# A change to a kernel

A Trainium2 kernel in raw Bass. Each change is traced through the code before it is run; then its result is given, and at the end why.

## The inputs

From the reference program:

~~~python
D_MODEL = 1024
BATCH = 1
SEQ = 256
DEPTH = 2
D_FF = 2816
N_EVEN = (DEPTH + 1) // 2
N_ODD = DEPTH // 2
N_ADA = 9
EPS = 1e-6
NEG_INF = -1e30
Q_BLOCK = 128
CONV_WIDTH = 512
CONV_GROUPS = 8
CONV_TAPS = 3
MLA_HEADS = 8
MLA_NOPE = 64
MLA_ROPE = 32
MLA_V = 64
Q_LORA = 256
KV_LORA = 128
ROPE_THETA = 10000.0
HY_IN = 3 * CONV_WIDTH + Q_LORA + KV_LORA + MLA_ROPE
HY_MIX = CONV_WIDTH + MLA_HEADS * MLA_V
NSA_HEADS = 16
NSA_KV_HEADS = 2
NSA_GROUP = NSA_HEADS // NSA_KV_HEADS
NSA_DK = 64
CMP_BLOCK = 32
CMP_STRIDE = 16
CMP_HID = 128
SLC_BLOCK = 64
N_SEL = 8
WINDOW = 512
FORCE_SCORE = 1e4
NSA_KV_W = 2 * NSA_KV_HEADS * NSA_DK
NSA_IN = NSA_HEADS * NSA_DK + 3 * NSA_KV_W + 3 * NSA_HEADS
HEAD_DIM = 64
MEM_DIM = D_MODEL // 4
MEM_HEADS = MEM_DIM // HEAD_DIM
MEM_LEN = 256
FOX_DIM = D_MODEL - MEM_DIM
FOX_HEADS = FOX_DIM // HEAD_DIM
CONV_DIM = D_MODEL - MEM_DIM
CONV_WIDTH_2 = 31
D_FF_2 = ((8 * D_MODEL // 3 + 127) // 128) * 128
N_EXPERTS = 8
TOP_K = 2
DEPTH_3 = 1
def setup_inputs(seed=0):
    out = dict(first_inputs(seed))
    for name, value in second_inputs(seed + 1).items():
        if name != "x":
            out[name + "_2"] = value
    for name, value in third_inputs(seed + 2).items():
        if name != "x":
            out[name + "_3"] = value
    return out
def setup_inputs(seed=0):
    import zlib
    import numpy as np
    out = dict(_drawn_inputs(seed))
    spreads = {}
    factors = {'hy_q_norm': 7.921,
     'hy_kv_norm': 8.0,
     'nsa_cmp_pe': 3.291,
     'nsa_gate_b': 6.179,
     'norm_mix_2': 4.004,
     'norm_mem_2': 8.0,
     'g_mq_2': 8.0,
     'g_mk_2': 8.0,
     'fox_g_q_2': 5.473,
     'fox_g_k_2': 4.301,
     'conv_b_in_2': 5.188,
     'conv_ln_g_2': 2.843,
     'conv_ln_b_2': 3.45,
     'q_norm_g_3': 5.06,
     'k_norm_g_3': 4.608,
     'norm_xattn_g_3': 6.756,
     'norm_mem_g_3': 4.302,
     'xq_norm_g_3': 7.039,
     'xk_norm_g_3': 6.845,
     'conv_b_3': 36.603,
     'norm_ffn_g_3': 3.67}
    for name, (base, spread) in spreads.items():
        noise = np.random.default_rng([zlib.crc32(name.encode()), seed]).standard_normal(out[name].shape)
        drawn = base * np.exp(spread * noise) if base else spread * noise
        out[name] = __import__('jax').numpy.asarray(drawn.astype(out[name].dtype))
    for name, factor in factors.items():
        out[name] = (out[name] * factor).astype(out[name].dtype)
    return out
~~~

## The kernel

This version passes the check below. Parts that the changes do not touch are left out, as marked.

~~~python
from contextlib import ExitStack
import numpy as np
import concourse.bass as bass
from concourse import mybir
F32 = mybir.dt.float32
F32R = mybir.dt.float32r
BF16 = mybir.dt.bfloat16
I32 = mybir.dt.int32
ACT = mybir.ActivationFunctionType
ALU = mybir.AluOpType
AX = mybir.AxisListType.X
P = 128
# ... lines 13 to 15 left out
RING = 4
RAW = 3
CR = 1024
HB = 4
# ... lines 20 to 23 left out
def const_table():
    cols, at, n = [], {}, 0
# ... lines 26 to 34 left out
    put("iota", np.tile(np.arange(S), (P, 1)))
# ... lines 36 to 83 left out
    tt = np.arange(S)
# ... lines 85 to 89 left out
SMALL = [
# ... lines 91 to 99 left out
    ("conv_ln_b_2", (0,), "cols"), *[("conv_dw_2", (0, i), "cols") for i in range(31)],
    ("norm_mix_g_3", (0,), "cols"), ("pool_scale_3", (0,), "cols"), ("q_norm_g_3", (0,), "twice"),
    ("k_norm_g_3", (0,), "twice"), ("norm_xattn_g_3", (0,), "cols"), ("norm_mem_g_3", (0,), "cols"),
    ("xq_norm_g_3", (0,), "cols"), ("xk_norm_g_3", (0,), "cols"), ("norm_ffn_g_3", (0,), "cols"),
    *[("conv_w_3", (0, i), "cols") for i in range(3)], ("conv_b_3", (0,), "cols"),
]
WIDTH = {"c": 8, "ada_b": 72, "norm_g": 8, "final_g": 8, "hy_q_norm": 2, "hy_kv_norm": 1, "hy_conv_w": 4,
# ... lines 107 to 111 left out
def small_at():
    at, n = {}, 0
    for name, idx, _ in SMALL:
        at[(name,) + idx] = n
        n += WIDTH[name]
    return at, n
# ... lines 118 to 124 stand in the diff
        self.known, self.n, self.point, self.bank, self.specs, self.raws = known, {}, {}, {}, [], []
        self.place_of = {}
    def tick(self, sem, keys):
        self.n[sem] = self.n.get(sem, 0) + 1
        for k in keys:
            self.put(sem, k)
    def put(self, sem, key):
        v = self.n.get(sem, 0)
        assert self.point.setdefault((sem, key), v) == v, (sem, key)
    def at(self, sem, key):
        return 1 if self.known is None else self.known.point[(sem, key)]
    def chunk_at(self, key):
        return 0 if self.known is None else self.known.place_of[key]
    def raw_user(self, i):
        if self.known is None:
            return "dve"
        return [s for s in ("mm", "dve") if (s, ("raw", i)) in self.known.point][0]
# ... lines 142 to 145 left out
class Net:
    def __init__(self, nc, ctx, dram, out, count):
        self.nc, self.dram, self.out, self.count = nc, dram, out, count
        def sb(name, shape, dt=F32):
            return ctx.enter_context(nc.sbuf_tensor(name, shape, dt))
        _, self.cat, persist = const_table()
        self.persist = persist
        self.sat, ns = small_at()
        self.X = sb("X", [P, 8, S])
        self.ca = sb("ca", [P, 8])
        self.hh = sb("hh", [P, 8, S], F32R)
        self.hl = sb("hl", [P, 8, S], F32R)
        self.gain = sb("gain", [P, 2, 3, 8])
        self.g12 = sb("g12", [P, 8])
        self.hh2 = self.hh[:, :, :].rearrange("p (a b) c -> p a (b c)", a=2)
# ... lines 161 to 166 stand in the diff
        self.sm = sb("sm", [P, ns])
        self.ones = sb("ones", [P, P])
        self.identb = sb("identb", [P, P], BF16)
        self.warm = sb("warm", [P, P], F32R)
        self.maskb = sb("maskb", [P, P], BF16)
        self.mod = sb("mod", [P, 2, 72])
        self.gs = sb("gs", [P, 2, 512])
        self.gf = sb("gf", [P, 2, 512])
# ... lines 175 to 183 left out
        with nc.sbuf_tensor("AR", [P, 12288], F32R) as a:
            self.AR = a
        with nc.sbuf_tensor("AF", [P, 10240], F32) as a, nc.sbuf_tensor("T", [P, 8, S], F32) as t:
# ... lines 187 to 189 left out
        self.sem = {s: ctx.enter_context(nc.semaphore("s_" + s)) for s in SEMS}
        self.ident = self.C("ident")
        self.lay()
    def C(self, name):
        o, n = self.cat[name]
        return self.cst[:, o:o + n]
    def V(self, *key):
        o = self.sat[key]
        return self.sm[:, o:o + WIDTH[key[0]]]
# ... lines 199 to 205 left out
        free = self.AF.shape[1] - 8 * S
# ... lines 207 to 212 left out
        self.s_ml2, self.s_mh2 = ar.take(8, S), ar.take(8, S)
# ... lines 214 to 298 left out
        self.cols = [(qb, kb) for qb in range(2) for kb in range(len(blocks[qb]))]
# ... lines 300 to 309 left out
    def __init__(self, key, sh, at=0, **fns):
        self.key, self.sh, self.at, self.fns = key, sh, at, fns
# ... lines 312 to 317 left out
    for _ in steps:
# ... lines 319 to 324 left out
class Side:
    own = None
    def __init__(self, net, e):
        self.N, self.e, self.count = net, e, net.count
# ... lines 329 to 333 left out
    def wait_ge(self, sem, what):
        v = what if isinstance(what, int) else self.count.at(sem, what)
        if self.seen.get(sem, 0) < v:
            self.e.wait_ge(self.N.sem[sem], v)
            self.seen[sem] = v
    def up(self, *keys):
        self.count.tick(self.own, keys)
        return self.N.sem[self.own], 1
    def over(self, *keys):
        self.count.tick("o" + self.own, keys)
        return self.N.sem["o" + self.own], 1
# ... lines 345 to 348 left out
    def here(self):
        return self.count.n.get(self.own, 0)
    def mark(self, key):
        self.count.put(self.own, key)
    def ps(self, key):
        return self.N.banks[self.count.bank[key]]
    def fence(self):
        self.mark(("fence", self.fences))
        self.fences += 1
# ... lines 358 to 363 stand in the diff
        return self.row[key] % 4
    def take_rt(self, key):
        return self.rt.setdefault(key, len(self.rt))
    def need_mod(self, l, part):
        while self.adan < l * 18 + 2 * part + 2:
            self.ada(self.adan, 0)
            self.ada(self.adan, 1)
            self.ada_sums(self.adan)
            self.adan += 1
    def network(self):
        self.start()
        self.memory()
        for l in range(2):
            for j in range(2):
                key = ("ff", l, j)
                self.need_mod(l, 7 if j else 1)
                if (key, "n") != FIRST:
# ... lines 381 to 397 left out
FIRST = (("ff", 0, 0), "n")
HEAD = [(g, q) for d, p in ((2, 3), (1, 0)) for q in range(4) for g in (d, p)]
DIRECT = (3, 0)
# ... lines 401 to 403 left out
def gain_of(net, which):
    if which[0] == "mod":
        _, l, j = which
        return net.gain[:, l, j, :], net.mod[:, l, 24 * j:24 * j + 8]
    return net.V(*which[1:]), None
class Pe(Side):
    own = "mm"
    def mm(self, out, l, r, start, stop, skip=False):
        if skip:
            return self.e.matmul(out, l, r, start=start, stop=stop, skip_group_check=True)
        return self.e.matmul(out, l, r, start=start, stop=stop)
    def mm3(self, out, lh, ll, rh, rl, start, stop, skip=False):
# ... lines 416 to 421 left out
    def take(self, key, bank=None):
# ... lines 423 to 425 left out
        before = self.held.get(bank)
        for sem in self.count.freed_by(before):
            self.wait_ge(sem, ("free", before))
        self.held[bank] = key
        self.count.bank[key] = bank
        return self.N.banks[bank]
    def chunk(self, spec):
        i = self.chunks
        self.chunks += 1
        if len(self.count.specs) <= i:
            self.count.specs.append(spec)
        self.wait_ge("lo", i + 1)
        b = i % HB
        return i, self.N.whi[:, b, :], self.N.wlo[:, b, :]
    def raw(self, spec):
# ... lines 441 to 454 stand in the diff
        self.take((key, "ss"))
        self.stat_part(key, tiles, range(n), inds)
    def stat_part(self, key, tiles, part, inds=None):
        n, b = len(tiles), self.ps((key, "ss"))
        for k in part:
            self.wait_ge("act", (key, "sq", k))
            for tb in range(2):
                l = tiles[k][:, tb * P:(tb + 1) * P]
                if key == "final":
                    self.wait_ge("dve", "g2")
                    i = self.mm(b[:, 2 * tb:2 * tb + 2], l, self.N.g2[:, k, :], k == 0 and tb == 0, k == n - 1, skip=True)
                elif inds is None:
                    i = self.mm(b[:, tb:tb + 1], l, self.N.ones[:, 0:1], k == 0 and tb == 0, k == n - 1, skip=True)
# ... lines 468 to 470 left out
        if part[-1] == n - 1:
# ... lines 472 to 478 left out
    def spread(self, key, bank=None, ready=("dve", "rstd")):
# ... lines 480 to 498 left out
    def heat(self, n):
        b = self.take(("heat", self.heats))
        self.heats += 1
        w = self.N.warm
        for _ in range(2 * n):
            self.mm(b[:, 0:S], w[:, :], w[:, :].unsqueeze(1).to_broadcast([P, 2, P]), True, True)
    def norm(self, key, X, which, n=8, T=None):
        T = self.N.T if T is None else T
        if key not in self.row:
# ... lines 508 to 514 left out
        N = self.N
# ... lines 516 to 525 left out
        N = self.N
# ... lines 527 to 533 left out
        N = self.N
# ... lines 535 to 545 left out
    def lin_steps(self, key, spec, h, nk=8, nj=2, off=0, chunk=None, hh=None, hl=None):
        N = self.N
        i, whi, wlo = chunk or self.chunk(spec)
        hh, hl = N.hh if hh is None else hh, N.hl if hl is None else hl
# ... lines 550 to 577 left out
    def lin(self, *a, **kw):
        for _ in self.lin_steps(*a, **kw):
            pass
    def nat_steps(self, key, spec, h, nk=8, wid=256, off=0, chunk=None, hh=None, hl=None):
        N = self.N
        i, whi, wlo = chunk or self.chunk(spec)
        hh, hl = N.hh if hh is None else hh, N.hl if hl is None else hl
# ... lines 585 to 599 left out
        for _ in self.nat_steps(*a, **kw):
# ... lines 601 to 603 left out
    def down_steps(self, key, f, nf, spec, hh, hl, ready, cuts=(3,)):
# ... lines 605 to 633 left out
        for _ in self.down_steps(*a):
            pass
    def out_steps(self, key, name, h, i, cuts=(3,)):
        return self.down_steps(key, i, 4, [(0, name, (0,), i * 256, 2, (0, 1024))], self.N.hh[:, 2 * i:2 * i + 2, :],
                               self.N.hl[:, 2 * i:2 * i + 2, :], lambda k: self.wait_ge("dve", (h, "h", 2 * i + k)), cuts)
    def out_proj(self, key, name, h, coef=None, parts=range(4)):
# ... lines 640 to 644 left out
    def ada(self, g, part):
# ... lines 646 to 649 left out
    def ada_sums(self, g):
        N = self.N
        b = self.take(("ada", g))
        self.wait_ge("dve", ("acc", g))
        for i in range(4):
            t = self.tr(b[:, i * P:(i + 1) * P], self.acc[:, g % 2, i * P:(i + 1) * P])
        t.then_inc(*self.up(("ada", g)))
    def ffn_specs(self, key):
# ... lines 658 to 665 left out
        _, l, j = key
# ... lines 667 to 669 left out
    def ffn(self, key, side, coef=None, conv=False):
        N = self.N
# ... lines 672 to 682 left out
        first = self.adan
# ... lines 684 to 701 left out
        N = self.N
# ... lines 703 to 763 left out
        for _ in fill or ():
            pass
        self.heads += len(seq)
    def to_T(self, key, nat, c0, n, h, k0, parts, bank=None):
# ... lines 768 to 776 left out
    def hybrid(self):
        N = self.N
# ... lines 779 to 796 left out
        cols = [h * 96 + d for h in range(8) for d in range(64)] + [h * 96 + 64 + d for h in range(8) for d in range(32)]
# ... lines 798 to 802 left out
        cols = [h * 128 + d for h in range(8) for d in range(64)]
# ... lines 804 to 806 left out
        for i, (x, n) in enumerate(((N.h_qr[:, 0, :], "qr"), (N.h_qr[:, 1, :], "qr"), (N.h_kv0[:, 1, :], "kv0"))):
            b = self.take(("hy", "rot", i))
            self.wait_ge("act", ("hy", n))
            self.mm(b[:, 0:S], N.C("rot32"), x, True, True).then_inc(*self.up(("hy", "rot", i)))
# ... lines 811 to 846 left out
    def nsa(self):
        N = self.N
# ... lines 849 to 854 left out
        def lin(n, i=0):
            if n == "q":
                return self.lin_steps(("nsa", n, i), [(0, name, (0,), 0, 8, (i * 256, 256))], "nsa")
            base = {"kc0": 1024, "kc1": 1152, "ks": 1280, "kw": 1536}[n]
            return self.lin_steps(("nsa", n), [(0, name, (0,), 0, 8, dup(base))], "nsa")
# ... lines 860 to 862 left out
        def hidden(kv, h, b):
# ... lines 864 to 870 left out
            t.then_inc(*self.up(("raw", r), *([("nsa", "hid", kv)] if h else [])))
# ... lines 872 to 886 left out
        def blocks():
# ... lines 888 to 894 left out
            t.then_inc(*self.up(("nsa", "cmp"), ("raw", i)))
# ... lines 896 to 985 left out
    def pair_stat(self, key):
        sq = self.N.gs[:, self.sq % 2, :]
        self.sq += 1
        self.stat(key, [sq[:, 0:S], sq[:, S:2 * S]], self.N.C("half"))
    def pair_rows(self, key):
        self.rows_of(key, 4)
    def pair_bcast(self, key):
        for k in range(2):
            self.bcast(key, self.N.C("ex")[:, k * P:(k + 1) * P], ("bc", k), k == 1)
    def direct(self, g, q):
        l, j = divmod(g, 18)
# ... lines 997 to 1011 stand in the diff
        self.wait_ge("dve", ("acc", g))
        for m in range(4):
            t = self.mm(b[:, m:m + 1], self.acc[:, g % 2, m * P:(m + 1) * P], N.ones[:, 0:1], True, True)
        t.then_inc(*self.up(("ada", g)))
    def memory(self):
# ... lines 1017 to 1039 stand in the diff
        next(nats[0])
        self.pair_rows("mk0")
        self.pair_stat("mk1")
# ... lines 1043 to 1048 left out
        self.mark(("stfree", self.row["mem"]))
        self.base, self.span = 4, 4
    def mem_heads(self, i, mq, mq2, mqkey):
        N = self.N
# ... lines 1053 to 1055 left out
        return Heads(("mem", i), MEM, at=12, q=lambda h: [mq2[h // 2] if h % 2 else mq[:, h // 2, :]],
                     k=lambda h: [N.m_mk[i][:, h // 2, :]],
                     v=lambda h, kb: N.m_mv[i][:, kb, h * 64:h * 64 + 64], ready=ready,
                     vready=lambda h: self.wait_ge("act", ("mem", i, "v", 1)))
    def fox(self):
        N = self.N
        self.fence()
        name = "fox_w_in_2"
        def lin(n, i):
            base = {"q": i * 256, "k": 768 + i * 256, "mq": 2316}[n]
            return self.lin_steps(("fox", n, i), [(0, name, (0,), 0, 8, (base, 256))], "fox")
# ... lines 1067 to 1090 left out
        self.mm(b[:, 12:24], N.C("tri_in"), N.x_lf[:, 1, :], False, True).then_inc(*self.up(("fox", "cs")))
# ... lines 1092 to 1136 left out
        def turned(i, bank=None):
            part = ("foxat", "nat", i) if i < 3 else (("mem", 0), "nat", 0)
# ... lines 1139 to 1155 left out
    def conv_layer(self):
        N = self.N
# ... lines 1158 to 1160 left out
        def lin(n, i):
            self.lin(("cv", n, i), [(0, name, (0,), 0, 8, ({"g": 768, "a": 0}[n] + i * 256, 256))], "cv")
# ... lines 1163 to 1187 left out
        for k, j in enumerate(CONV_ORDER):
            self.wait_ge(*(("dve", ("cv", "conv", j)) if j < 4 else ("act", ("cv", "conv", j))))
            for tb in range(2):
                t = self.mm(b[:, tb:tb + 1], N.c_acc[:, j, tb * P:(tb + 1) * P], N.ones[:, 0:1], k == 0 and tb == 0, k == 5,
                            skip=True)
# ... lines 1193 to 1207 left out
    def moe(self):
        N = self.N
# ... lines 1210 to 1219 left out
        t.then_inc(*self.up(("moe", "logits"), ("raw", i)))
# ... lines 1221 to 1234 left out
        self.mm(b[:, 8:16], N.C("tri_ex"), M[:, 1, :], False, True).then_inc(*self.up(("moe", "rank")))
# ... lines 1236 to 1240 left out
    def second(self, ex):
        N = self.N
        Sel, SelF = N.o_Sel, N.o_Sel.bitcast(F32)
        G = N.moes[:, 6, :].rearrange("p (t e) -> p t e", t=2)
# ... lines 1245 to 1295 left out
    def gather(self, ex):
        N = self.N
        Sel, SelF = N.e_Sel, N.e_Sel.bitcast(F32)
        G = N.moes[:, 6, :].rearrange("p (t e) -> p t e", t=2)
        for g in range(4):
            for lo, z in enumerate((N.hh2, N.hl2)):
# ... lines 1302 to 1308 left out
                t.then_inc(*self.up((ex, "ze", g, lo)))
# ... lines 1310 to 1318 left out
    def expert(self, ex):
        N = self.N
        SelT = N.e_SelT[ex % 4]
        nf = 14
        def up(ex, f):
            pair, zeh, zel = ex - ex % 2, N.e_zeh[:, ex % 2, :, :], N.e_zel[:, ex % 2, :, :]
            b = self.take((ex, "up", f))
            for h in range(2):
                i, whi, wlo = self.chunk([(256 * i, n, (0, ex), h * 512, 4, (f * 256, 256), 512)
                                          for i, n in enumerate(("moe_w_gate_2", "moe_w_up_2"))])
                self.count.place_of[(ex, f, h)] = i
                for k in range(4):
                    w, kk = slice(k * 512, (k + 1) * 512), 4 * h + k
                    self.wait_ge("act", (pair, "ze", kk // 2))
                    self.wait_ge("dve", (pair, "ze", kk // 2))
                    self.mm(b, zeh[:, kk, :], whi[:, w], kk == 0, False)
                    self.mm(b, zeh[:, kk, :], wlo[:, w], False, False)
                    t = self.mm(b, zel[:, kk, :], whi[:, w], False, kk == 7)
                t.then_inc(*self.up(("chunk", i), *([(ex, "up", f)] if h else []),
                                    *([(pair, "ze_end")] if h and f == nf - 1 and ex % 2 else [])))
        def turn(f):
            b = self.take((ex, "turn", f))
            self.wait_ge("dve", (ex, "gf", f))
# ... lines 1342 to 1385 left out
    def moba(self):
        N = self.N
# ... lines 1388 to 1392 left out
        def lin(n, i):
            base = {"q": 512, "k": 1024}[n] + i * 256
            return self.lin_steps(("moba", n, i), [(0, name, (0,), 0, 8, (base, 256))], "moba")
# ... lines 1396 to 1429 left out
        def mixed(g, raw):
            self.wait_ge("act", ("moba", "pooled", g))
            self.mm(self.ps(("moba", "pool", g))[:, S:2 * S], raw[1][:, g * P:(g + 1) * P], N.t_pool[:, g, :], True,
                    True).then_inc(*self.up(("moba", "mixed", g), *([("raw", raw[0])] if g == 3 else [])))
        def rest():
# ... lines 1435 to 1450 left out
            raw = self.raw([(g * P, "pool_w_3", (0, g), 0, 1, (0, 128)) for g in range(4)])
# ... lines 1452 to 1473 left out
        N = self.N
        self.fence()
        self.norm("mem3", N.a_xm, ("V", "norm_mem_g_3", 0))
        def lin(n, i):
            if n == "q":
                return self.lin_steps(("x3", n, i), [(0, "w_xq_3", (0,), 0, 8, (i * 256, 256))], "x3", hh=N.a_xh, hl=N.a_xl)
            return self.lin_steps(("x3", n, i), [(0, "w_xkv_3", (0,), 0, 8, (i * 256, 256))], "mem3")
# ... lines 1481 to 1553 left out
class Act(Side):
    own = "act"
    def act(self, out, in_, f, *keys, **kw):
        self.e.activation(out, in_, f, **kw).then_inc(*self.up(*keys))
    def split_to(self, i):
        N = self.N
        while self.splits <= min(i, len(self.count.specs) - 1):
            c = self.splits
            self.splits += 1
            self.wait_ge(f"land{c % RING}", 16 * (c // RING + 1))
# ... lines 1564 to 1569 stand in the diff
        self.split_to(self.chunks + HB - 1)
        self.chunks += 1
    def ready_x(self, k):
        if self.xn == 0:
            self.wait_ge("ld_x", 16)
        else:
            self.wait_ge("dve", ("x", self.xn, k))
    def start(self):
# ... lines 1578 to 1583 stand in the diff
    def tables(self):
# ... lines 1585 to 1592 stand in the diff
            if self.loaded:
                self.wait_ge("act", self.loaded)
            self.act(self.N.misc[:, 62:63], self.N.ones[:, 0:1], ACT.Sqrt)
# ... lines 1596 to 1601 left out
    def root(self, key, div, G=1, func=ACT.Sqrt):
        N = self.N
# ... lines 1604 to 1607 left out
        if func == ACT.Sqrt:
            self.act(st, self.ps((key, "ss"))[:, 0:2 * G], ACT.Sqrt, (key, "sqrt"), ("free", (key, "ss")),
                     scale=1.0 / div, bias=N.C("eps"))
# ... lines 1611 to 1623 left out
    def halves(self, key, T, hh, n, shift=None):
# ... lines 1625 to 1630 left out
    def norm(self, key, X, which, n=8, ready=None, T=None):
        N = self.N
# ... lines 1633 to 1637 left out
    def scale(self, key, X, which, n=8, T=None):
        N = self.N
        if which[0] == "mod":
            self.wait_ge("dve", ("part", which[1], 3 * which[2]))
        self.halves(key, N.T if T is None else T, N.hh, n, gain_of(N, which)[1])
    def final_norm(self):
        N = self.N
# ... lines 1645 to 1654 left out
    def copy_out(self, key, dst, n=2, scale=None, done=None):
        self.wait_ge("mm", key)
        kw = {} if scale is None else {"scale": scale}
        self.act(flat2(dst[:, 0:n, :]), self.ps(key)[:, 0:n * S], ACT.Copy, done or key, ("free", key), **kw)
# ... lines 1659 to 1661 left out
        ps, n = self.ps(key), 2 // len(dst2)
        self.act(flat2(dst), ps, ACT.Copy, scale=half[:, 0:1])
# ... lines 1664 to 1666 left out
    def copy_nat(self, key, dst, wid=256, scale=None):
# ... lines 1668 to 1670 left out
            self.act(dst(tb), self.ps((key, tb))[:, 0:wid], ACT.Copy, (*key, tb), ("free", (key, tb)), **kw)
    def ada(self, g, part):
        pass
    def ada_sums(self, g):
        pass
    def ffn(self, key, side, coef=None, conv=False):
        N = self.N
# ... lines 1678 to 1681 left out
        def up_a(f):
# ... lines 1683 to 1687 left out
            if f >= 2:
                self.wait_ge("dve", (key, "gf", f - 2))
            self.act(N.gs[:, f % 2, :], self.ps((key, "a", f)), ACT.Silu, (key, "s", f), ("free", (key, "a", f)))
        def up_b(f):
            self.chunk()
            if conv:
# ... lines 1694 to 1696 left out
                if f >= 2:
                    self.wait_ge("dve", (key, "gf", f - 2))
                self.act(N.gs[:, f % 2, :], N.cv[:, 0, :], ACT.Silu, (key, "s", f))
            self.wait_ge("dve", (key, "gf", f))
# ... lines 1701 to 1715 left out
    def conv3(self, key, half, f, acc):
        N = self.N
        s = 0 if half == "a" else 1
        c = [(N.V("conv_w_3", 0, i) if i < 3 else N.V("conv_b_3", 0))[:, s * 22 + 2 * f:s * 22 + 2 * f + 2] for i in range(4)]
        if f >= 1:
            if half == "a":
                self.wait_ge("act", (key, "s", f - 1))
            else:
                self.wait_ge("dve", (key, "gf", f - 1))
# ... lines 1725 to 1727 left out
    def out_proj(self, key, name, h, coef=None):
# ... lines 1729 to 1732 left out
        N = self.N
# ... lines 1734 to 1752 left out
        for _ in fill or ():
# ... lines 1754 to 1756 left out
        N = self.N
# ... lines 1758 to 1760 left out
            self.act(flat2(N.hh[:, i:i + m, :]), self.ps((key, i))[:, 0:m * S], ACT.Copy, (key, "hi", i))
    def hybrid(self):
        N = self.N
# ... lines 1764 to 1822 left out
        N = self.N
# ... lines 1824 to 1829 left out
        def lin(n, i=0):
            if n == "q":
                self.copy_out(("nsa", n, i), N.n_q[:, 2 * i:2 * i + 2, :], scale=0.125)
            else:
                d, d2 = {"ks": (N.n_ks, N.n_ks2), "kw": (N.n_kw, N.n_kw2)}[n]
                self.copy_halves(("nsa", n), d, [flat2(d2)])
# ... lines 1836 to 1920 left out
    def memory(self):
        N = self.N
        self.adan = 4
        ms = N.misc[:, 34:36]
        def upper(i, hh):
            gain = N.V("norm_mem_2", i)
            for k in range(8):
                self.act(hh[:, k, :], N.s_xm[:, k, :], ACT.Copy, (("mem", i), "hi", k), scale=gain[:, k:k + 1])
        def keys(i):
            self.copy_out(("mem", i, "k"), N.m_mk[i])
            self.pair_squares(f"mk{i}", N.m_mk[i], "act", ("mem", i, "k"))
# ... lines 1932 to 1938 left out
        def values(i):
            self.wait_ge("dve", ("mem", "rstd"))
            self.copy_nat(("mem", i, "v"), lambda tb: N.m_mv[i][:, tb, :], scale=N.st[:, self.row["mem"], :])
        self.wait_ge("ld_mem", 16)
# ... lines 1943 to 1956 stand in the diff
        self.wait_ge("act", ("mem", "ms"))
        keys(0)
        self.split_to(4)
# ... lines 1960 to 1962 left out
        self.split_to(5)
# ... lines 1964 to 1969 left out
        N = self.N
# ... lines 1971 to 1987 left out
        def lin(n, i):
            d = {"q": N.x_q, "k": N.x_k, "mq": N.x_mq}[n][:, 2 * i:2 * i + 2, :]
            self.copy_out(("fox", n, i), d)
            key = "fm" if n == "mq" else f"f{n}{i}"
            m = FOX_NORMS.index(key)
            if m >= 3:
                self.wait_ge("dve", (FOX_NORMS[m - 3], "h", 1))
            self.wait_ge("act", ("fox", n, i))
            self.act(N.x_sq[key], flat2(d), ACT.Square, (key, "sq", 0), (key, "sq", 1))
# ... lines 1997 to 2060 left out
        N = self.N
# ... lines 2062 to 2115 left out
        N = self.N
# ... lines 2117 to 2132 left out
    def second(self, ex):
        N = self.N
        gate = N.misc[:, 40:41]
        for g in range(2):
            self.wait_ge("omm", ("oze", ex, g))
            self.e.activation(N.o_ze[:, 4 * g:4 * g + 4, :], N.banks[g].rearrange("p (a b) -> p a b", a=4),
                              ACT.Copy).then_inc(*self.over(*([("ozeh", ex)] if g else [])))
        self.wait_ge("omm", ("oselT", ex))
        self.e.activation(N.o_SelT, N.banks[2][:, 0:S], ACT.Copy).then_inc(*self.over())
        self.e.activation(gate, N.banks[2][:, 256:257], ACT.Copy).then_inc(*self.over(("ogs", ex)))
        for f in range(14):
            for h in range(3):
# ... lines 2145 to 2147 left out
                self.e.dma_start(N.o_w[c % 2], N.dram["w"][self.count.chunk_at((ex, f, h))]).then_inc(N.sem[f"oland{c % 2}"], 16)
# ... lines 2149 to 2155 left out
            self.e.activation(N.o_g, N.banks[4][:, 0:256], ACT.Copy).then_inc(*self.over(("og", ex, f)))
# ... lines 2157 to 2179 left out
    def expert(self, ex):
        N = self.N
        nf = 14
        def up(ex, f):
            self.chunk()
            self.chunk()
            self.wait_ge("mm", (ex, "up", f))
            if f >= 2 or ex:
                self.wait_ge("dve", (ex, "gf", f - 2) if f >= 2 else (ex - 1, "gf", nf - 2 + f))
            self.act(N.gs[:, f % 2, 0:256], self.ps((ex, "up", f))[:, 0:256], ACT.Silu, (ex, "s", f))
# ... lines 2190 to 2219 left out
        N = self.N
# ... lines 2221 to 2225 left out
        def lin(n, i):
            d = {"q": N.t_q, "k": N.t_k}[n][:, 2 * i:2 * i + 2, :]
            self.copy_out(("moba", n, i), d)
            self.pair_squares(f"mb{n}{i}", d, "act", ("moba", n, i))
# ... lines 2230 to 2289 left out
        N = self.N
# ... lines 2291 to 2295 left out
        def lin(n, i):
            d = {"q": N.a_q, "k": N.a_k}[n][:, 2 * i:2 * i + 2, :]
            self.copy_out(("x3", n, i), d)
            self.pair_squares(f"{n}{i}", d, "act", ("x3", n, i))
# ... lines 2300 to 2359 left out
class Dve(Side):
    own = "dve"
    def tt(self, out, a, b, op, *keys):
        self.e.tensor_tensor(out, a, b, op).then_inc(*self.up(*keys))
# ... lines 2364 to 2374 left out
    def red(self, out, a, *keys, negate=False):
        self.e.tensor_reduce(out=out, in_=a, axis=AX, op=ALU.max, negate=negate).then_inc(*self.up(*keys))
    def split_to(self, i):
        N = self.N
        while self.splits <= min(i, len(self.count.specs) - 1):
# ... lines 2380 to 2385 stand in the diff
    def chunk(self):
        self.split_to(self.chunks + HB - 1)
        self.chunks += 1
    def start(self):
        self.e.memset(self.N.ones[:, :], 1.0).then_inc(*self.up("ones"))
# ... lines 2391 to 2393 left out
        self.wait_ge("act", "consts")
    def rinv(self, key, G=1):
        st = self.N.st[:, self.take_row(key), 0:2 * G]
        self.wait_ge("act", (key, "sqrt"))
        self.rec(st, st, (key, "rstd"))
    def lower(self, key, T, hl, hh, tiles, shift=None):
        for k in tiles:
            self.wait_ge("act", (key, "hi", k))
            if shift is None:
                self.tt(hl[:, k, :], T[:, k, :], hh[:, k, :].bitcast(F32), ALU.subtract, (key, "h", k))
            else:
                self.stt(hl[:, k, :], T[:, k, :], shift[:, k:k + 1], hh[:, k, :].bitcast(F32), ALU.add, ALU.subtract,
                         (key, "h", k))
# ... lines 2407 to 2412 left out
    def norm(self, key, X, which, n=8):
        self.rinv(key)
        self.scale(key, X, which, n)
    def scale(self, key, X, which, n=8, gain=None):
        N = self.N
        gain, shift = gain_of(N, which) if gain is None else (gain, None)
        if which and which[0] == "mod":
            self.wait_ge("dve", ("part", which[1], 3 * which[2] + 1))
# ... lines 2421 to 2429 left out
        N = self.N
# ... lines 2431 to 2435 left out
        N = self.N
# ... lines 2437 to 2440 left out
    def ada(self, g, part):
        for q in (2 * part, 2 * part + 1):
            self.ada_quarter(g, q)
    def ada_quarter(self, g, q):
        N = self.N
# ... lines 2446 to 2453 stand in the diff
            if q == 0 and k == 0:
                self.ts(a, col, w, None, ALU.mult, None, *keys)
            else:
                self.wait_ge("dve", self.here())
                self.stt(a, col, w, a, ALU.mult, ALU.add, *keys)
    def ada_sums(self, g):
        N = self.N
        l, j = divmod(g, 18)
        m = slice(4 * j, 4 * j + 4)
# ... lines 2463 to 2468 stand in the diff
                self.part_sums(l, part)
            return
        turned = self.ps(("ada", g)).rearrange("p (a b) -> p a b", a=4)
        self.e.tensor_reduce(out=cols, in_=turned, axis=AX, op=ALU.add).then_inc(*self.up(("free", ("ada", g))))
        self.wait_ge("dve", self.here())
        self.tt(cols, cols, N.V("ada_b", l)[:, m], ALU.add)
        if j % 2:
            self.part_sums(l, part)
    def part_sums(self, l, part):
        N = self.N
        self.wait_ge("dve", self.here())
        mm = N.mod[:, l, part * 8:part * 8 + 8]
        if part % 3 == 1:
            self.stt(N.gain[:, l, part // 3, :], mm, 1.0, N.V("norm_g", l, part // 3), ALU.add, ALU.mult)
        elif part in (2, 8):
            self.ts(mm, mm, 0.5, None, ALU.mult, None)
        self.mark(("part", l, part))
    def finish(self, key, coef):
        N = self.N
        if coef:
            self.wait_ge("dve", ("part", *coef))
# ... lines 2490 to 2499 left out
    def ffn(self, key, side, coef=None, conv=False):
        N = self.N
# ... lines 2502 to 2530 left out
        first = self.adan
# ... lines 2532 to 2553 left out
        N = self.N
# ... lines 2555 to 2563 left out
    def out_proj(self, key, name, h, coef=None):
# ... lines 2565 to 2568 left out
        N = self.N
# ... lines 2570 to 2615 left out
        for _ in fill or ():
# ... lines 2617 to 2619 left out
        N = self.N
# ... lines 2621 to 2627 left out
    def to_T(self, key, n, h, k0):
        N = self.N
        for i in range(k0, k0 + n, 2):
            m = min(2, k0 + n - i)
            self.wait_ge("act", (key, "hi", i))
            hi = flat2(N.hh[:, i:i + m, :])
            self.tt(flat2(N.hl[:, i:i + m, :]), self.ps((key, i))[:, 0:m * S], hi.bitcast(F32), ALU.subtract,
                    ("free", (key, i)), *[(h, "h", i + j) for j in range(m)])
    def hybrid(self):
        N = self.N
# ... lines 2638 to 2706 left out
            self.tt(ang, self.ps(key)[:, 0:S], N.h_Sn, ALU.mult, ("free", key))
# ... lines 2708 to 2715 left out
        def conv_side():
# ... lines 2717 to 2739 left out
            for i in range(4):
                self.wait_ge("act", ("hyo", "hi", i))
# ... lines 2742 to 2757 left out
    def nsa(self):
        N = self.N
# ... lines 2760 to 2804 left out
        def block_shares():
            self.wait_ge("act", ("nsa", "ce"))
            self.e.tensor_reduce(out=c32, in_=p32, axis=AX, op=ALU.add).then_inc(*self.up())
# ... lines 2808 to 2837 left out
        for _ in range(3):
# ... lines 2839 to 2938 left out
    def memory(self):
        N = self.N
        self.adan = 4
        def lower(i, hh, hl):
            gain = N.V("norm_mem_2", i)
            for k in range(8):
                self.wait_ge("act", (("mem", i), "hi", k))
                self.stt(hl[:, k, :], N.s_xm[:, k, :], gain[:, k:k + 1], hh[:, k, :].bitcast(F32), ALU.mult, ALU.subtract,
                         (("mem", i), "h", k))
        def columns(part):
            for g, q in HEAD[4 * part:4 * part + 4]:
                if g in DIRECT:
                    self.raws += 1
                else:
                    self.ada_quarter(g, q)
        columns(0)
        self.wait_ge("ld_mem", 16)
# ... lines 2956 to 2971 stand in the diff
        b, gain, shift = self.ps((FIRST, "bc"))[:, 0:S], *gain_of(N, ("mod", 0, 0))
# ... lines 2973 to 2978 stand in the diff
        self.rinv("mk0", 4)
        self.pair("mk0", N.m_mk[0], N.V("g_mk_2", 0))
        self.split_to(5)
        self.rinv("mk1", 4)
# ... lines 2983 to 2989 left out
        N = self.N
# ... lines 2991 to 3081 left out
    def conv_layer(self):
        N = self.N
# ... lines 3084 to 3152 left out
        for j in range(8):
# ... lines 3154 to 3157 left out
            if j >= 2:
                self.wait_ge("act", ("cvo", "hi", j - 2))
# ... lines 3160 to 3162 left out
    def moe(self):
        N = self.N
# ... lines 3165 to 3199 left out
        def lower(k):
            key = ("moe", "zT", k)
            hi, lo = [a[:, :, k * P:(k + 2) * P] for a in (N.hh2, N.hl2)]
            self.wait_ge("act", key)
            self.tt(lo, self.ps(key).rearrange("p (t a) -> p t a", t=2), hi.bitcast(F32), ALU.subtract, ("free", key))
# ... lines 3205 to 3232 left out
        N = self.N
# ... lines 3234 to 3241 left out
    def second(self, ex):
        N = self.N
# ... lines 3244 to 3246 left out
            self.e.tensor_scalar(N.o_Sel[:, tb, :], N.C("iota")[:, P:2 * P], RK[:, tb, ex:ex + 1], M[:, tb, ex:ex + 1],
                                 ALU.is_equal, ALU.mult).then_inc(*self.over(*([("osel", ex)] if tb else [])))
# ... lines 3249 to 3254 left out
        for k in range(0, 8, 2):
# ... lines 3256 to 3259 left out
            self.e.tensor_tensor(x, x, N.banks[k // 2], ALU.add).then_inc(*self.over(("ox", ex, k)))
# ... lines 3261 to 3281 left out
        N = self.N
# ... lines 3283 to 3286 left out
        def up(ex, f):
            self.chunk()
            self.chunk()
            self.wait_ge("act", (ex, "s", f))
            if f >= 2 or ex:
                self.wait_ge("mm", (ex, "turn", f - 2) if f >= 2 else (ex - 1, "turn", nf - 2 + f))
            self.tt(N.gf[:, f % 2, 0:256], N.gs[:, f % 2, 0:256], self.ps((ex, "up", f))[:, 256:512], ALU.mult, (ex, "gf", f),
                    ("free", (ex, "up", f)))
# ... lines 3295 to 3326 left out
    def moba(self):
        N = self.N
# ... lines 3329 to 3343 left out
                self.tt(N.t_tmp, self.ps(key)[:, 0:S], Sn, ALU.mult, ("free", key))
# ... lines 3345 to 3373 left out
        def rest():
# ... lines 3375 to 3396 left out
            for g in range(4):
                self.wait_ge("act", ("mobao", "hi", g))
# ... lines 3399 to 3408 left out
        N = self.N
# ... lines 3410 to 3471 left out
        pass
class Pool(Side):
    own = "pool"
# ... lines 3475 to 3484 stand in the diff
        f = self.fence()
        self.wait_ge("mm", f)
        self.wait_ge("act", f)
        self.wait_ge("dve", f)
    def table(self, name, dst, col, n, nrows=P):
        self.load(name, dst, self.N.dram["cst"][0:nrows, col:col + n])
    def raw_to(self, n):
        N = self.N
# ... lines 3493 to 3501 stand in the diff
        for g in range(4):
            self.ada(g, 0)
            self.ada(g, 1)
        self.adan = 4
    def use_raws(self, n):
        self.chunks += n
        self.raw_to(min(self.chunks + RAW, len(self.count.raws)))
    def ada_sums(self, g):
        pass
# ... lines 3511 to 3515 left out
    def ffn(self, key, side, coef=None, conv=False):
        self.fence()
        for _ in range(side):
# ... lines 3519 to 3524 left out
        for _ in range(n):
            self.fence()
    def hybrid(self):
        N = self.N
# ... lines 3529 to 3531 left out
        for _ in range(2):
# ... lines 3533 to 3542 left out
        N = self.N
# ... lines 3544 to 3550 left out
        N = self.N
# ... lines 3552 to 3555 left out
    def cross(self):
        N = self.N
        self.after()
        self.load("mem3", N.a_xm, N.dram["mem3"])
    def finish_all(self):
        pass
class Sp(Side):
    own = "sp"
    def network(self):
        N = self.N
        self.wait_ge("ld_x", 16)
        for i in range(len(self.count.specs)):
# ... lines 3568 to 3574 stand in the diff
        self.e.dma_start(N.out, N.X[:, :, :]).then_inc(N.sem["stored"], 16)
        self.wait_ge("stored", 16)
    def xn_end(self):
        return max((k[1] for s, k in self.count.point if isinstance(k, tuple) and k[0] == "x"), default=0)
def dram_aps(nc, n_chunks, n_raw):
    ns, nconst = small_at()[1], const_table()[0].shape[1]
    shapes = {"w": ((n_chunks, P, CH), F32), "r": ((n_raw, P, CR), F32), "cst": ((P, nconst), F32), "small": ((P, ns), F32),
# ... lines 3582 to 3586 left out
def packed(specs, inputs, width):
    w = np.zeros((len(specs), P, width), np.float32)
    for i, parts in enumerate(specs):
        for col, name, idx, row, nk, cols, *pitch in parts:
# ... lines 3591 to 3624 left out
def write(nc, count):
    n, m = (len(count.known.specs), len(count.known.raws)) if count.known else (1024, 1024)
    dram, out = dram_aps(nc, n, m)
    with ExitStack() as ctx:
# ... lines 3629 to 3631 left out
        def _(e):
            Pe(net, e).network()
        @block.scalar
        def _(e):
            Act(net, e).network()
        @block.vector
        def _(e):
            Dve(net, e).network()
        @block.gpsimd
        def _(e):
            Pool(net, e).network()
        @block.sync
        def _(e):
            Sp(net, e).network()
def build(new_nc):
    first = Count()
    write(new_nc(), first)
    count = Count(first)
# ... lines 3650 to 3661 left out
~~~

## The check

Each version is built for the chip and then run in the instruction-level simulator with its race detector on. The run must end, and the outputs must be finite and agree with the reference within bounds. A version can fail by a data race, a semaphore race, a deadlock, NaN or inf, wrong values, a read of memory that it has not written, or a refusal by the build. The simulator fills memory that was never written with NaN and refuses most reads of bytes that still belong to an earlier tile.

## Change 1, to the kernel above

~~~diff
--- before.py
+++ after.py
@@ -118,7 +118,7 @@
 FOX_NORMS = ("fk0", "fq0", "fk1", "fq1", "fk2", "fq2", "fm")
 CROSS_NORMS = ("k0", "k1", "k2", "k3", "q0", "q1", "q2", "q3")
 LOADS = ("cst", "small", "x", "mem", "pos", "rot3", "pool3", "mem3")
-SEMS = ("mm", "act", "dve", "hi", "lo", *(f"land{i}" for i in range(RING)), *(f"raw{i}" for i in range(RAW)),
+SEMS = ("mm", "act", "dve", "hi", "lo", *(f"land{i}" for i in range(RING)), *(f"raw{i}" for i in range(RAW)), *(f"first{i}" for i in range(16)),
         *("ld_" + n for n in LOADS), "stored", "omm", "oact", "odve", "oland0", "oland1")
 class Count:
     def __init__(self, known=None):
@@ -161,6 +161,8 @@
         self.hl2 = self.hl[:, :, :].rearrange("p (a b) c -> p a (b c)", a=2)
         self.ring = sb("ring", [P, RING, CH])
         self.rring = sb("rring", [P, RAW, CR])
+        with nc.sbuf_tensor("first", [P, len(HEAD), CR], F32) as a:
+            self.first = a
         self.whi = sb("whi", [P, HB, CH], F32R)
         self.wlo = sb("wlo", [P, HB, CH], F32R)
         self.cst = sb("cst", [P, persist])
@@ -358,6 +360,12 @@
         return ("fence", self.fences - 1)
     def new_x(self):
         self.xn += 1
+    def raw_place(self, i):
+        N = self.N
+        if i < len(HEAD):
+            return N.first[:, i // 4 * 2 + i % 2 + i // 2 % 2 * 2 * HB, :], f"first{i}", 16
+        i -= len(HEAD)
+        return N.rring[:, i % RAW, :], f"raw{i % RAW}", 16 * (i // RAW + 1)
     def take_row(self, key):
         self.row[key] = self.rn
         self.rn += 1
@@ -441,14 +449,15 @@
         i = self.raws
         self.raws += 1
         self.count.raws.append(spec)
-        self.wait_ge(f"raw{i % RAW}", 16 * (i // RAW + 1))
-        return i, self.N.rring[:, i % RAW, :]
+        c, sem, n = self.raw_place(i)
+        self.wait_ge(sem, n)
+        return i, c
     def ready(self, h, k):
         self.wait_ge("dve", (h, "h", k))
     fresh = None
     def start(self):
         self.wait_ge("dve", "ones")
-        self.wait_ge("act", "consts")
+        self.wait_ge("act", "warm")
     def stat(self, key, tiles, inds=None):
         n = len(tiles)
         self.take_row(key)
@@ -997,15 +1006,19 @@
         b = self.take(("ada", g)) if q == 0 else self.ps(("ada", g))
         i, c = self.raw([(0, "ada_w", (l,), q * 256, 2, (j * 512, 512))])
         for k in range(2):
-            w = self.N.ca[:, 2 * q + k:2 * q + k + 1]
-            for m in range(4):
-                o = k * 512 + m * P
-                t = self.mm(b[:, m:m + 1], c[:, o:o + P], w, q == 0 and k == 0 and m == 0, q == 3 and k == 1, skip=True)
+            w = self.N.ca[:, 2 * q + k:2 * q + k + 1].to_broadcast([P, P])
+            t = self.mm(b, w, c[:, k * 512:(k + 1) * 512], q == 0 and k == 0, q == 3 and k == 1)
         t.then_inc(*self.up(("raw", i), *([("ada", g)] if q == 3 else [])))
     def skipped(self, g, q):
         l, j = divmod(g, 18)
         self.raws += 1
         self.count.raws.append([(0, "ada_w", (l,), q * 256, 2, (j * 512, 512))])
+    def columns(self, a, b):
+        for g, q in HEAD[a:b]:
+            if g in DIRECT:
+                self.direct(g, q)
+            else:
+                self.skipped(g, q)
     def column_sums(self, g):
         N = self.N
         b = self.take(("ada", g))
@@ -1017,23 +1030,23 @@
         N = self.N
         self.base, self.span = 0, 7
         self.adan = 4
-        for g, q in HEAD[:8]:
-            (self.direct if g in DIRECT else self.skipped)(g, q)
+        self.heat(13)
+        self.wait_ge("act", "consts")
+        self.columns(0, 8)
         self.stat("mem", [N.s_tm[:, k, :] for k in range(8)])
+        self.column_sums(2)
         self.stat(FIRST, [N.T[:, k, :] for k in range(8)])
-        self.column_sums(2)
-        for g, q in HEAD[8:12]:
-            (self.direct if g in DIRECT else self.skipped)(g, q)
+        self.columns(8, 12)
         self.wait_ge("ld_cst", 16)
         self.wait_ge("act", "tables")
         self.spread(FIRST, 7)
-        for g, q in HEAD[12:]:
-            (self.direct if g in DIRECT else self.skipped)(g, q)
         halves = ((N.s_mh, N.s_ml), (N.s_mh2, N.s_ml2))
-        for i, (hh, hl) in enumerate(halves):
-            self.lin(("mem", i, "k"), [(0, "w_mem_kv_2", (i,), 0, 8, (0, 256))], ("mem", i), hh=hh, hl=hl)
-            if i == 0:
-                self.column_sums(1)
+        def key(i):
+            self.lin(("mem", i, "k"), [(0, "w_mem_kv_2", (i,), 0, 8, (0, 256))], ("mem", i), hh=halves[i][0], hl=halves[i][1])
+        key(0)
+        self.columns(12, 16)
+        key(1)
+        self.column_sums(1)
         self.pair_stat("mk0")
         nats = [self.nat_steps(("mem", i, "v"), [(0, "w_mem_kv_2", (i,), 0, 8, (256, 256))], ("mem", i), hh=hh, hl=hl)
                 for i, (hh, hl) in enumerate(halves)]
@@ -1564,6 +1577,9 @@
             if c >= HB:
                 self.wait_ge("mm", ("chunk", c - HB))
                 self.wait_ge("lo", c - HB + 1)
+            else:
+                for i in range(4 * c, 4 * c + 4):
+                    self.wait_ge(self.count.raw_user(i), ("raw", i))
             self.e.activation(N.whi[:, c % HB, :], N.ring[:, c % RING, :], ACT.Copy).then_inc(N.sem["hi"], 1)
             self.count.tick("hi", ())
     def chunk(self):
@@ -1578,6 +1594,7 @@
         N = self.N
         self.wait_ge("dve", "ones")
         self.act(N.misc[:, 62:63], N.ones[:, 0:1], ACT.Silu)
+        self.act(N.warm[:, :], N.ones[:, :], ACT.Copy, "warm")
         self.wait_ge("ld_small", 16)
         self.act(N.ca[:, :], N.V("c", 0), ACT.Silu, "consts")
         self.loaded = self.here()
@@ -1585,8 +1602,7 @@
         N = self.N
         self.wait_ge("ld_cst", 16)
         self.act(N.identb[:, :], N.C("ident"), ACT.Copy)
-        self.act(N.maskb[:, :], N.C("mask"), ACT.Copy)
-        self.act(N.warm[:, :], N.C("iota")[:, 0:P], ACT.Copy, "tables")
+        self.act(N.maskb[:, :], N.C("mask"), ACT.Copy, "tables")
     loaded = 0
     def squares(self, key, X, n, ready, T):
         if n == 8:
@@ -1943,14 +1959,14 @@
         upper(0, N.s_mh)
         self.squares("mem", N.s_xm, 8, lambda k: None, N.s_tm)
         self.squares(FIRST, N.X, 8, lambda k: self.wait_ge("ld_x", 16), N.T)
-        self.tables()
+        self.wait_ge("ld_cst", 16)
         self.wait_ge("mm", ("mem", "ss"))
         self.act(ms, self.ps(("mem", "ss"))[:, 0:2], ACT.Identity, ("mem", "ms"), scale=EPS / 1024, bias=N.C("eps2"))
         self.root("mem", 1024)
-        self.split_to(0)
+        upper(1, N.s_mh2)
         self.root(FIRST, 1024)
-        upper(1, N.s_mh2)
-        self.split_to(2)
+        self.tables()
+        self.split_to(1)
         self.wait_ge("dve", ("part", 0, 0))
         self.halves(FIRST, N.T, N.hh, 8, gain_of(N, ("mod", 0, 0))[1])
         self.split_to(3)
@@ -2380,6 +2396,9 @@
             c = self.splits
             self.splits += 1
             self.wait_ge("hi", c + 1)
+            if c < HB:
+                for i in range(4 * c, 4 * c + 4):
+                    self.wait_ge(self.count.raw_user(i), ("raw", i))
             self.e.tensor_tensor(N.wlo[:, c % HB, :], N.ring[:, c % RING, :], N.whi[:, c % HB, :].bitcast(F32),
                                  ALU.subtract).then_inc(N.sem["lo"], 1)
             self.count.tick("lo", ())
@@ -2446,8 +2465,8 @@
         a = self.acc[:, g % 2, :]
         i = self.raws
         self.raws += 1
-        c = N.rring[:, i % RAW, :]
-        self.wait_ge(f"raw{i % RAW}", 16 * (i // RAW + 1))
+        c, sem, n = self.raw_place(i)
+        self.wait_ge(sem, n)
         for k in range(2):
             col, w = c[:, k * 512:(k + 1) * 512], N.ca[:, 2 * q + k:2 * q + k + 1]
             keys = ([("raw", i)] if k else []) + ([("acc", g)] if k and q == 3 else [])
@@ -2463,6 +2482,17 @@
         part = j // 2
         self.wait_ge("mm", ("ada", g))
         cols = N.mod[:, l, m]
+        if g in DIRECT:
+            diag = N.gf[:, 0, :].rearrange("p (a b) -> p a b", a=4)
+            self.tt(diag, self.ps(("ada", g)).rearrange("p (a b) -> p a b", a=4),
+                    N.ident.unsqueeze(1).to_broadcast([P, 4, P]), ALU.mult, ("free", ("ada", g)))
+            self.wait_ge("dve", self.here())
+            self.e.tensor_reduce(out=cols, in_=diag, axis=AX, op=ALU.add).then_inc(*self.up())
+            self.wait_ge("dve", self.here())
+            self.tt(cols, cols, N.V("ada_b", l)[:, m], ALU.add)
+            if j % 2:
+                self.part_sums(l, part)
+            return
         if g < 4:
             self.tt(cols, self.ps(("ada", g))[:, 0:4], N.V("ada_b", l)[:, m], ALU.add, ("free", ("ada", g)))
             if j % 2:
@@ -2956,16 +2986,13 @@
         lower(0, N.s_mh, N.s_ml)
         columns(1)
         self.rinv("mem")
+        lower(1, N.s_mh2, N.s_ml2)
+        self.rinv(FIRST)
+        self.split_to(0)
         columns(2)
-        self.split_to(0)
-        self.rinv(FIRST)
-        columns(3)
-        lower(1, N.s_mh2, N.s_ml2)
-        self.split_to(1)
-        for g in range(2, 4):
-            self.ada_sums(g)
-        for g in range(2):
-            self.ada_sums(g)
+        self.wait_ge("ld_cst", 16)
+        self.ada_sums(2)
+        self.ada_sums(3)
         self.wait_ge("ld_x", 16)
         self.wait_ge("dve", ("part", 0, 1))
         self.wait_ge("mm", (FIRST, "bc"))
@@ -2973,6 +3000,10 @@
         for k in range(8):
             self.stt(N.T[:, k, :], N.X[:, k, :], gain[:, k:k + 1], b, ALU.mult, ALU.mult, (FIRST, "n", k),
                      *([("free", (FIRST, "bc"))] if k == 7 else []))
+        columns(3)
+        self.split_to(1)
+        self.ada_sums(0)
+        self.ada_sums(1)
         self.split_to(2)
         self.lower(FIRST, N.T, N.hl, N.hh, range(8), shift)
         self.split_to(4)
@@ -3475,10 +3506,12 @@
     def start(self):
         N = self.N
         self.load("small", N.sm[:, :], N.dram["small"])
-        self.raw_to(RAW)
+        self.raw_to(4)
         self.load("mem", N.s_xm, N.dram["mem2"])
+        self.raw_to(8)
+        self.load("x", N.X[:, :, :], N.dram["x"])
         self.load("cst", N.cst[:, :], N.dram["cst"][:, 0:N.persist])
-        self.load("x", N.X[:, :, :], N.dram["x"])
+        self.raw_to(len(HEAD) + RAW)
     def load(self, name, dst, src):
         self.e.dma_start(dst, src).then_inc(self.N.sem["ld_" + name], 16)
     def after(self):
@@ -3493,9 +3526,10 @@
         while self.raws < n:
             i = self.raws
             self.raws += 1
-            if i >= RAW:
+            c, sem, _ = self.raw_place(i)
+            if i >= len(HEAD) + RAW:
                 self.wait_ge(self.count.raw_user(i - RAW), ("raw", i - RAW))
-            self.e.dma_start(N.rring[:, i % RAW, :], N.dram["r"][i]).then_inc(N.sem[f"raw{i % RAW}"], 16)
+            self.e.dma_start(c, N.dram["r"][i]).then_inc(N.sem[sem], 16)
     def ada(self, g, part):
         self.use_raws(2)
     def memory(self):
@@ -3568,7 +3602,7 @@
             if i >= RING:
                 self.wait_ge("lo", i - RING + 1)
             elif i:
-                self.wait_ge(self.count.raw_user(3 * i + 2), ("raw", 3 * i + 2))
+                self.wait_ge(self.count.raw_user(2 * i + 8), ("raw", 2 * i + 8))
             self.e.dma_start(N.ring[:, i % RING, :], N.dram["w"][i]).then_inc(N.sem[f"land{i % RING}"], 16)
         for k in range(8):
             self.wait_ge("dve", ("x", self.xn_end(), k))
~~~

### Trace

**Step 1. The hunks in order.**
- SEMS gains `first0`..`first15`.
- A `first` tensor [P,16,1024] F32 is allocated in its own `with`, just before `whi` and `wlo`.
- `raw_place` maps raws 0..15 to `first` and later raws to `rring`.
- `Pe.raw` uses it, and `Pe.start` waits "warm" instead of "consts".
- `direct` becomes a [P,512] matmul with a broadcast `ca` column as stationary. `columns` is added.
- Pe `memory` gets a heat and a new order.
- Act `split_to` waits for raws 4c..4c+3 when c < 4. `warm` is written from `ones`. "tables" moves to the `maskb` copy. Act `memory` is reordered.
- Dve gets the same raw waits and uses `raw_place`. `ada_sums` gains a diagonal path through `gf`, and `memory` is reordered.
- Pool's load order and its raw threshold change.
- Sp's pacing waits use raw 2i+8.

**Step 2. Does `first` coincide with `whi`+`wlo`?** An expert chunk uses four slices of 512, so a chunk is 2048 words and `whi` is 4×8 KiB = 32 KiB. `wlo` is the same. `first` is 16×4 KiB = 64 KiB, so peak space does not grow. AR (12288 words) against AF+T (10240+2048) already shows the scoped overlay idiom. The definition of CH itself is left out.

The place formula gives: i=0→0, 1→1, 2→8, 3→9, 4→2, 5→3, 6→10, 7→11, 12→6, 13→7, 14→14, 15→15. `whi` slot c covers places 2c and 2c+1, which are raws 4c and 4c+1. `wlo` slot c covers 8+2c and 9+2c, which are raws 4c+2 and 4c+3. Both engines wait for exactly 4c..4c+3. The places are a permutation, so no raw overwrites another.

**Step 3. Does every raw have a user tick?** HEAD is (2,0),(3,0),(2,1),(3,1).. and then (1,0),(0,0)... Even indices have g=2 or 1 and go to Dve, whose `ada_quarter` ticks ("raw", i) at k=1. Odd indices have g=3 or 0 and go to Pe, where `direct` ticks `("raw", i)`. `raw_user` finds one of them for each of the 16. Each reader waited `first{i}` ≥ 16 first, so Act's overwrite is also ordered after the DMA.

**Step 4. The ring after raw 15.** i=16,17,18 become 0,1,2, and `raw0..2` count to 16. i=19 waits for raw 16's user and takes slot 0, with value 32. `if i >= len(HEAD) + RAW` matches that reuse. Pool's `raw_to(19)` in start needs no wait. The four `ada` pairs bring `chunks` to 16 and ask for 19, already issued. Each `first` semaphore has one DMA and one value, so no increment is ambiguous.

**Step 5. The new `direct`.** Stationary is [128,128] with step 0 from fp32 `ca`; moving is [128,512] fp32; output is 512 fp32, one whole bank. Every output row is the same sum over k of ca·w. Start is true only at q=0, k=0. Could another group's start clear its bits? The open group keeps its bank until `("free", ("ada", g))`, and the stats and column sums take other banks. `ca` is covered by `self.wait_ge("act", "consts")` before `columns(0, 8)`.

**Step 6. The diagonal.** `diag` = ps[p, a, b]·I[p, b]; reducing b leaves ps[p, a·128+p], the same layout the column path gives. One PSUM input and one SBUF input, both from partition 0, are legal for VectorE. `N.ident` lies in `cst`, and `self.wait_ge("ld_cst", 16)` precedes `ada_sums(2)`. The Trainium skill says a Vector read after write needs a semaphore; `self.wait_ge("dve", self.here())` stands between multiply and reduce and between reduce and add. The second use of `gf`, for g=0, follows the completed reduce. Groups 2,3 finish part 1 and groups 0,1 finish part 0, since j=3 and j=1 call `part_sums`.

**Step 7. Heat.** `warm` is F32R, written by Act from `ones` after "ones"; Pe waits "warm". It was formerly read only after "tables"; later heats come after the earlier write too. Nobody frees the heat bank, but its next holder is Pe itself, which runs matmuls in order.

**Step 8. Is there a cycle among the reordered parts?**
- Pe: heat; raws 1,3,5,7; mem stat; column_sums(2), which needs acc 2 from Dve `columns(1)`, before any `rinv`; FIRST stat; raws 9,11; spread; key(0); raws 13,15; key(1); column_sums(1).
- Act: root mem needs the mem stat. upper(1) follows, then root FIRST, tables, and hi 1 and hi 2.
- Dve: rinv mem; lower(1), served by upper(1), which Act issues before root FIRST; rinv FIRST, which releases the spread; split_to(0), which needs hi 1, and that needs land0 and raws 0..3.

Hi 2 needs land1. Sp sends chunk 1 after raw 10, which Dve does in `columns(2)` right after split_to(0). Hi 1 alone releases that, so no loop forms.

Dve then needs (FIRST,"bc"), which Pe gives before key(0). Next come raws 12,14, and split_to(1) with hi 2. `ada_sums(0)` needs raw 15 on Pe, after key(0), which needs lo 1 only. `ada_sums(1)` needs column_sums(1) after key(1), which needs lo 2, already given by split_to(1). Act waits part (0,0), does halves, then hi 3 and 4. Those need raws 8..15, all finished, and chunks 2,3, sent after raws 12,14. Dve's split_to(2) follows `ada_sums(1)`, so Act is not held.

**Step 9. Banks.** `take`'s choice is left out. If it rotates over seven, heat is 0, ada3 1, mem ss 2, ada2 3, FIRST ss 4, ada0 5, key(0) 6, key(1) 0, ada1 1. Bank 1 is freed by `ada_sums(3)`, which Dve issues before it needs ada1. One extra take in the spread would shift ada1 to bank 2, freed by Act's root. Neither case blocks.

**Step 10. Early overwrites.** s_mh2 and s_ml2 are written sooner. If `s_tm` shares their bytes (its placing is left out), upper(1) follows Act's wait on ("mem","ss"), and lower(1) follows rinv mem. Both are after Pe's reads. `acc` slot 0 serves g=2 and slot 1 serves g=1, so Pe's read of slot 0 does not meet `columns(2)`. Rows are still taken mem first, then FIRST, on all engines. `eps` and `eps2` are covered by Act's new `ld_cst` wait before the root.

**Step 11. Weighing.** No fault was found. The riskiest new access is Act's write of `whi` over raws still being read; it is closed by `self.wait_ge(self.count.raw_user(i), ("raw", i))` over 4c..4c+3 on both Act and Dve. What remains uncertain is the unseen `take` and spread code. The forecast is that the version passes.

Verdict before the run: it passes the check (chance of passing: 85 in 100).

### Result

The version deadlocked.

~~~text
DeadlockException: Deadlock detected!
simulate(): machine quiescent with 40 timeline(s) still parked — deadlock:
  core 0 I-207: parked on SemWait { wait: SyncWait { sync_type: semaphore, id: 104, ant_name: Some("s_lo"), wait_mode: sem_ge_imm, wait_value: Some(2), wait_reg: None }, receive_overhead_ns: 29 }
~~~

## Trying a fix

The message shows a wait for `s_lo` to reach 2, so chunk 0 was split and chunk 1 was not. Likely the waiter is Pe in `key(1)`. In both `split_to(self, i)` the added `for i in range(4 * c, 4 * c + 4)` overwrites the argument that `while self.splits <= min(i, ...)` tests. Dve's `split_to(0)` leaves chunk 0 with i = 3 and goes on to chunk 1, where it waits for hi 2. Act needs `land1` for that, and Sp sends chunk 1 only after raw 10. Dve reads raw 10 in `columns(2)`, which stands behind `split_to(0)`: a cycle. Step 8 took the limit as kept. The repair must preserve the limit, so both loops need another variable. Moving Sp's pacing would leave both functions running on to chunk 15.

~~~diff
--- before.py
+++ after.py
@@ -1579,6 +1579,6 @@
                 self.wait_ge("lo", c - HB + 1)
             else:
-                for i in range(4 * c, 4 * c + 4):
-                    self.wait_ge(self.count.raw_user(i), ("raw", i))
+                for r in range(4 * c, 4 * c + 4):
+                    self.wait_ge(self.count.raw_user(r), ("raw", r))
             self.e.activation(N.whi[:, c % HB, :], N.ring[:, c % RING, :], ACT.Copy).then_inc(N.sem["hi"], 1)
             self.count.tick("hi", ())
@@ -2398,6 +2398,6 @@
             self.wait_ge("hi", c + 1)
             if c < HB:
-                for i in range(4 * c, 4 * c + 4):
-                    self.wait_ge(self.count.raw_user(i), ("raw", i))
+                for r in range(4 * c, 4 * c + 4):
+                    self.wait_ge(self.count.raw_user(r), ("raw", r))
             self.e.tensor_tensor(N.wlo[:, c % HB, :], N.ring[:, c % RING, :], N.whi[:, c % HB, :].bitcast(F32),
                                  ALU.subtract).then_inc(N.sem["lo"], 1)
~~~

With `r` in both loops, `split_to(0)` stops after chunk 0 and Dve reaches raw 10, which releases chunk 1 and hi 2. The waits for raws 4c to 4c+3 stay, so the overlay keeps its guard. The patch adds no tick and no space. The remaining risk is a fault that the deadlock hid: a race over `first`, the earlier writes of `s_mh2` and `s_ml2`, or a bank choice in the left-out part of `take`. The printed orders hold, so a pass is likely. Chance of passing: 88 in 100.

The patched version passed the check.

The run confirms that with `r` in both loops the deadlock is gone and that no race or wrong value shows behind it; the patched version was not run on a chip. The patch cures the fault: every wait for raws 4c to 4c+3 stays, and no overlap or part of the change is given up. Neither hunk was tested alone. The message names no engine; that Pe is the waiter is read from the printed order of the streams.

## Why change 1 failed

Python's `for` assigns its variable in the scope of the whole function, so a bound that shares the name is lost when the enclosing `while` tests it again. Before the change nothing in either `split_to` assigned `i`.

Renaming it only in Dve would likely still hang (not run). Act would run on to c=6, whose wait for `("chunk", 2)` comes before `keys(0)`, while Pe reaches chunk 2 only after `pair_stat("mk0")`, which needs the squares from `keys(0)`. The cyclic waits are in the emitted streams, so a chip would hang too; the Trainium skill's page "Debugging Trainium Hangs" names unsatisfiable semaphore waits as a cause.

The trace in hindsight. Step 8 went wrong at "Hi 1 alone releases that, so no loop forms." It assumed that `split_to(0)` emits one chunk, though it had the edges needed for the cycle. One more trip through the `while` would have closed it: after the inner loop with c=0, `i` is 3, and `self.splits` = 1 passes the test. Both the header `def split_to(self, i)` and the `while` line are printed.

The same assumption makes "already given by split_to(1)" false for the failing version, since Dve never gets there, and likewise the claim that Act goes on to hi 3 and hi 4 only after the halves. In the patched version both hold. Steps 2 and 3 checked which raws the loop waits for, but not what it does to the name it assigns. Step 11 then cited those very waits, in their loop, as the line that closes the riskiest access. The place map, the `rring` counts and the Sp thresholds recount correctly.

To carry over. When a change adds a `for` loop or another assignment inside a function, check whether the name it sets is one that the function still reads afterwards, such as the bound of an enclosing `while`. If it is, run the enclosing loop for a second trip with the new value before trusting the order of what it emits.
